# A change to a kernel

A Trainium2 kernel in raw Bass. Each change is traced through the code before it is run; then its result is given, and at the end why.

## The inputs

From the reference program:

~~~python
D_MODEL = 1024
BATCH = 1
SEQ = 512
DEPTH = 1
HEAD_DIM = 64
ROPE_THETA = 10000.0
EPS = 1e-6
ATTN_SCALE = HEAD_DIM ** -0.5
Q_BLOCK = 128
DSA_HEADS = 8
DSA_Q_RANK = 256
DSA_KV_RANK = 128
IDX_HEADS = 8
IDX_DIM = 64
IDX_SCALE = IDX_HEADS ** -0.5 * IDX_DIM ** -0.5
DSA_TOPK_MAX = 256
NSA_HEADS = 8
NSA_KV_HEADS = 2
NSA_GROUP = NSA_HEADS // NSA_KV_HEADS
CMP_BLOCK = 32
CMP_STRIDE = 16
SLC_BLOCK = 64
SLC_COUNT = 16
WINDOW = 512
FORCE_BONUS = 1e4
MIX_WIDTH = DSA_HEADS * HEAD_DIM + NSA_HEADS * HEAD_DIM
IN_SIZES = (DSA_Q_RANK, DSA_KV_RANK, IDX_DIM, IDX_HEADS,
            NSA_HEADS * HEAD_DIM, 3 * 2 * NSA_KV_HEADS * HEAD_DIM, NSA_HEADS * 3)
IN_WIDTH = sum(IN_SIZES)
MEM_LEN = 256
XATTN_HEADS = 4
XATTN_HEAD_DIM = 128
D_FF = 4 * D_MODEL
GRID_W = 64
CTX_LEN = 256
N_ADA = 6
HG_HEADS = 8
HG_DK = 128
HG_DV = 128
HG_CHUNK = 64
CONV_CH = 1024
CONV_K = 31
ATT_HEADS = 8
ATT_KV_HEADS = 4
ATT_GROUP = ATT_HEADS // ATT_KV_HEADS
HEAD_DIM_2 = 128
PEER_HEADS = 8
def setup_inputs(seed=0):
    out = dict(first_inputs(seed))
    for name, value in second_inputs(seed + 1).items():
        if name != "x":
            out[name + "_2"] = value
    return out
def setup_inputs(seed=0):
    import zlib
    import numpy as np
    out = dict(_drawn_inputs(seed))
    spreads = {}
    factors = {'dsa_ckv_g': 4.19,
     'dsa_qn_g': 6.202,
     'dsa_kn_g': 6.979,
     'nsa_qn_g': 6.222,
     'nsa_kn_g': 5.336,
     'norm2_g': 7.792,
     'mem_norm_g': 5.128,
     'xq_norm_g': 7.234,
     'xk_norm_g': 7.205,
     'norm3_g': 4.834,
     'conv_b_2': 60.778,
     'conv_ln_g_2': 19.187,
     'conv_ln_b_2': 19.49,
     'att_qn_g_2': 11.268}
    for name, (base, spread) in spreads.items():
        noise = np.random.default_rng([zlib.crc32(name.encode()), seed]).standard_normal(out[name].shape)
        drawn = base * np.exp(spread * noise) if base else spread * noise
        out[name] = __import__('jax').numpy.asarray(drawn.astype(out[name].dtype))
    for name, factor in factors.items():
        out[name] = (out[name] * factor).astype(out[name].dtype)
    return out
~~~

## The kernel

This version passes the check below. Parts that the changes do not touch are left out, as marked.

~~~python
from contextlib import ExitStack
import itertools
import numpy as np
import concourse.bass as bass
from concourse import mybir
F32 = mybir.dt.float32
U32 = mybir.dt.uint32
U8 = mybir.dt.uint8
ALU = mybir.AluOpType
ACT = mybir.ActivationFunctionType
AX = mybir.AxisListType.X
EPS = 1e-6
# ... lines 13 to 33 left out
    def step(self, *name):
        self.n += 1
        if name:
            self.named[name] = self.n
        return self.sem, 1
    def at(self, *name):
        return self.sem, self.named.get(name, 1) if not self.known else self.named[name]
# ... lines 41 to 54 left out
    P = property(lambda self: self.line("tensor"))
    A = property(lambda self: self.line("scalar"))
    V = property(lambda self: self.line("vector"))
# ... lines 58 to 65 left out
def drain(g, n):
    for _ in range(n):
        if next(g, 0) == 0:
            return
def build(nc, d, out):
    ctx = ExitStack()
    with ctx:
# ... lines 73 to 75 left out
        A = ctx.enter_context(nc.sbuf_tensor("arena", [128, NF], F32))
        LM = ctx.enter_context(nc.sbuf_tensor("lmask", [128, 15 * 128], U8))
        PS = ctx.enter_context(nc.psum_tensor("ps", [128, 8, 512], F32))
# ... lines 79 to 82 left out
        BANKS = tuple(range(8))
        user, turn, where = {}, {}, {}
        def bank(t, which, line, *name):
            k = turn.get(which, 0)
            turn[which] = k + 1
            b = which[k % len(which)]
            if b in user:
                t.wait_ge(*user[b][0].at(*user[b][1]))
            user[b] = (line, name)
            where[line, name] = b
            return b
        def held(line, *name):
            return where.get((line, name), 0)
        NSLOT = 3
        CTXP = (2, 4, 6, 3, 5, 7, 16, 17)
        ORDER = ([("w_in", c) for c in range(4)] + [("w_ada", c) for c in range(9)] + [("w_cmp", 0), ("w_cmp", 1)]
# ... lines 99 to 106 stand in the diff
        used = {}
        def panel(name, c=0):
            k = ORDER.index((name, c))
            n = 8 * 224 if (name, c) == ("w_in", 3) else 4096
            return A[:, (k % NSLOT) * 4096:(k % NSLOT) * 4096 + n]
        def w3(name, c=0, k=8):
            return panel(name, c).rearrange("p (k n) -> p k n", k=k)
        def loaded(name, c=0):
            k = ORDER.index((name, c))
            n = sum(ORDER[j][0] != "scratch" for j in range(k % NSLOT, k + 1, NSLOT))
            return slot_sem[k % NSLOT], 16 * n
        def done(name, c, line):
            used[name, c] = (line.sem, line.n)
        def before_slot(name, c=0):
            k = ORDER.index((name, c))
            return used.get(ORDER[k - NSLOT], (slot_sem[0], 1))
# ... lines 123 to 129 left out
        X = take(4096).rearrange("p (i n) -> p i n", i=4)
        HTf = take(4096)
        HT = HTf.rearrange("p (k n) -> p k n", k=8)
# ... lines 133 to 167 left out
        def trans_scalar(a, st, tag, dst, nt, nk=8, flip=0, g=None):
# ... lines 169 to 174 left out
        def trans_vector(v, st, tag, dst, nt, nk=8, flip=0, g=None):
# ... lines 176 to 183 left out
        def mm_tok(t, b, hT, nk, w, n, i):
            for k in range(nk):
                x = t.matmul(PS[:, b, 0:n], hT[:, k, i * 128:(i + 1) * 128], w[:, k, :], start=k == 0, stop=k == nk - 1)
            return x
# ... lines 188 to 213 left out
        def weights(s, first, last):
            for name, c in ORDER[first:last]:
# ... lines 216 to 220 left out
                s.dma_start(panel(name, c), d[name.rstrip("+")][c] if src is None else src
                            ).then_inc(slot_sem[ORDER.index((name, c)) % NSLOT], 16)
# ... lines 223 to 248 left out
        def proj_tensor(t):
            t.wait_ge(*n1.A.at("h", 7))
            t.wait_ge(*n1.V.at("h", 6))
            for c in range(4):
                n = proj_width(c)
                t.wait_ge(*loaded("w_in", c))
                for i in range(4):
                    f = 4 * c + i
                    b = bank(t, BANKS, pj.A if f % 2 else pj.V, "f", f)
                    mm_tok(t, b, HT, 8, w3("w_in", c), n, i).then_inc(*pj.P.step("f", f))
# ... lines 259 to 310 left out
            v.tensor_scalar(SS[:, 8:12], SS[:, 0:4], 1.0 / 256, EPS, ALU.mult, ALU.add).then_inc(*lp.V.step("va"))
# ... lines 312 to 685 left out
        s_cx, s_gl = sem("s_cx"), sem("s_gl")
# ... lines 687 to 834 left out
                        st.V.own(v).tensor_tensor(r[:, 3:4], u["part"], r[:, 3:4], ALU.mult).then_inc(*st.V.step())
# ... lines 836 to 1095 left out
        def xattn_tensor(t):
# ... lines 1097 to 1103 left out
            t.wait_ge(*loaded("w_xq"))
            for i in range(4):
                b = bank(t, BANKS, xa.A, "q", i)
                mm_tok(t, b, HT, 8, w3("w_xq"), 512, i).then_inc(*xa.P.step("q", i))
# ... lines 1108 to 1117 left out
        def xattn_scalar(a):
# ... lines 1119 to 1122 left out
            for i in range(4):
                a.wait_ge(*xa.P.at("q", i))
                a.activation(QX[:, i, :], PS[:, held(xa.A, "q", i), :], ACT.Copy).then_inc(*xa.A.step("q", i))
# ... lines 1126 to 1130 left out
        def xattn_gpsimd(g):
            for i in range(4):
                drain(head_norm_gpsimd(g, xa, i, 4, ST2), 10)
        def xattn_vector(v):
            for i in range(4):
                v.wait_ge(*xa.A.at("q", i))
                drain(head_norm_vector(v, xa, i, QX[:, i, :], 4, 128, pr("xqn"), SQf[:, 0:512], ST2), 10)
# ... lines 1138 to 1146 left out
        s_spill = sem("s_spill")
        def ffn_gpsimd(g):
# ... lines 1149 to 1152 left out
            g.dma_start(XS, X.rearrange("p i n -> p (i n)")).then_inc(s_spill, 16)
# ... lines 1154 to 1168 left out
        def ffn_tensor(t):
            wait_all(t, xo.V)
            for c in range(8):
                t.wait_ge(*loaded("w_ff_in", c))
                for a in range(4):
                    b = bank(t, BANKS, ff.A, "h", 4 * c + a)
                    mm_feat(t, b, HT, 8, w3("w_ff_in", c), a, 512).then_inc(*ff.P.step("h", 4 * c + a))
                done("w_ff_in", c, ff.P)
            t.wait_ge(*ff.V.at("h", 31))
            for c in range(2):
                for kk in range(4):
# ... lines 1180 to 1182 left out
                            modulated_tensor(t, X, 4, "mx", k)
                    t.wait_ge(*loaded("w_ff_out", 4 * c + kk))
# ... lines 1185 to 1195 left out
                modulated_tensor(t, X, 4, "mx", k)
# ... lines 1197 to 1204 left out
        def ffn_vector(v):
# ... lines 1206 to 1214 left out
            for k in range(4):
                modulated_vector(v, 4, HT, 0, "mx", k)
            add_x(1)
            for k in range(4, 8):
                modulated_vector(v, 4, HT, 0, "mx", k)
        top[0] = BASE
# ... lines 1221 to 1227 stand in the diff
        STG = A[:, NF - 1024:NF]
        asd = stage("aside")
        def aside_tensor(t):
            for j, f in enumerate(ASIDE):
                t.wait_ge(*loaded("w_in2", f))
                w = w3("w_in2", f)
                for i in range(4):
# ... lines 1235 to 1241 stand in the diff
                    x.then_inc(*asd.P.step(j, i))
                    done("w_in2", f, asd.P)
                    yield
        def aside_scalar(a):
            for j in range(NA):
                for i in range(4):
                    yield
                    if i % 2 == 0 and (i or j):
                        a.wait_ge(s_gd[j if i else j - 1], 16 if i else 32)
                    a.wait_ge(*asd.P.at(j, i))
                    a.activation(STG[:, 512 * (i % 2):512 * (i % 2) + 512], PS[:, held(asd.A, j, i), :], ACT.Copy
                                 ).then_inc(*asd.A.step(j, i))
                    yield
        def aside_gpsimd(g):
            for j in range(NA):
                for i in range(4):
                    yield
                    if i % 2:
                        g.wait_ge(*asd.A.at(j, i))
                        g.dma_start(GD[j, :, 512 * (i - 1):512 * (i + 1)], STG).then_inc(s_gd[j], 16)
                    yield
        Q, KF, KBk, BF, BB = [take(2048) for _ in range(5)]
        V = take(2048).rearrange("p (i n) -> p i n", i=4)
        TFo = top[0]
# ... lines 1266 to 1279 left out
        STf = A[:, TFo + 3072:TFo + 7168]
# ... lines 1281 to 1288 left out
        def c3(ap):
            return ap.rearrange("p (c t) -> p c t", t=128)
# ... lines 1291 to 1310 stand in the diff
                v.tensor_tensor(u[:, 15:527], u[:, 15:527], cv, ALU.mult).then_inc(*tap.V.step())
                tap.V.own(v).tensor_scalar(cv, u[:, 0:512], dw[:, k:k + 1], pr("cb")[:, k:k + 1], ALU.mult, ALU.add
                                           ).then_inc(*tap.V.step())
                yield
                for j in range(1, 31):
                    tap.V.own(v).scalar_tensor_tensor(out=cv, in0=u[:, j:j + 512], scalar=dw[:, 8 * j + k:8 * j + k + 1], in1=cv,
# ... lines 1317 to 1340 stand in the diff
            a.activation(lf, B, ACT.Abs).then_inc(*st.A.step())
            yield
# ... lines 1343 to 1370 left out
        class Beside:
            def __init__(self, *work):
                self.work = list(work)
            def steps(self, n):
                while n and self.work:
                    if next(self.work[0], 0) == 0:
                        self.work.pop(0)
                    else:
                        n -= 1
        LEVELS = [(dr, w) for dr in range(2) for w in (64, 32, 16, 8, 4, 2, 1)]
        ALLSTEPS = 10 ** 6
        def sides(ap, w):
            return ap.rearrange("p (n s t) -> p n s t", s=2, t=w)
        def hgrn_tensor(t, gq, fill):
# ... lines 1385 to 1389 left out
            t.wait_ge(*loaded("w_in2", gq))
            for f in range(4):
                b = bank(t, BANKS, st.V, "q", f)
                mm_feat(t, b, HT, 8, w3("w_in2", gq), f, 512).then_inc(*st.P.step("q", f))
            done("w_in2", gq, st.P)
            for dr in range(2):
                c = 2 + 2 * dr + gq
                t.wait_ge(*loaded("w_in2", c))
                for f in range(4):
                    b = bank(t, BANKS, st.A, "z", dr, f)
                    mm_feat(t, b, HT, 8, w3("w_in2", c), f, 512).then_inc(*st.P.step("z", dr, f))
                done("w_in2", c, st.P)
            c = 6 + gq
            t.wait_ge(*loaded("w_in2", c))
            for i in range(4):
# ... lines 1405 to 1412 stand in the diff
                nc_ = (2, 4)[part]
                n = 128 * nc_
                for dr in range(2):
                    t.wait_ge(*st.V.at("kd", part, dr))
                    for h in range(4):
                        fill(1 if gq == 0 else 0)
# ... lines 1419 to 1429 left out
            for hp in range(2):
                def blend(lv):
                    dr, w = LEVELS[lv]
                    W = sides(WL[lv % 4], w)[:, :, 1 - dr, :]
                    t.wait_ge(*st.V.at("wk", hp, lv))
                    for h in range(2):
# ... lines 1436 to 1440 left out
                        x.then_inc(*st.P.step("bl", hp, lv, h))
# ... lines 1442 to 1446 left out
                t.wait_ge(*st.V.at("dsum", hp))
                q2 = Q[:, 1024 * hp:1024 * hp + 1024]
                for h in range(2):
# ... lines 1450 to 1453 left out
                    x.then_inc(*st.P.step("dg", hp, h))
                t.wait_ge(*st.V.at("dg", hp, 1))
                t.wait_ge(*st.V.at("qf", hp))
                for h in range(2):
# ... lines 1458 to 1465 left out
                    x.then_inc(*st.P.step("o", hp, h))
                if hp == 0:
                    t.wait_ge(*st.A.at("o", 0, 1))
            c = 8 + gq
            t.wait_ge(*loaded("w_in2", c))
            for i in range(4):
                b = bank(t, BANKS, st.V, "g", i)
                mm_tok(t, b, HT, 8, w3("w_in2", c), 512, i).then_inc(*st.P.step("g", i))
            done("w_in2", c, st.P)
            t.wait_ge(*st.V.at("og", 3))
            trans_tensor(t, st, "ot", O3, 4, nk=4)
        def hgrn_scalar(a, gq, fill):
            st = hg[gq]
            if gq:
# ... lines 1480 to 1490 stand in the diff
                for f in range(4):
                    ps = PS[:, held(st.A, "z", dr, f), :]
# ... lines 1493 to 1514 stand in the diff
                    a.activation(el[dr], el[dr], ACT.Exp).then_inc(*st.A.step())
                    a.activation(kd[dr], kd[dr], ACT.Exp).then_inc(*st.A.step("kd", part, dr))
            for part in range(2):
                n = (256, 512)[part]
                for dr in range(2):
                    for h in range(4):
                        fill(1 if gq == 0 else 0)
                        a.wait_ge(*st.P.at("kt", part, dr, h))
                        a.activation(KDT[h % 2][:, 0:n], PS[:, held(st.A, "kt", part, dr, h), 0:n], ACT.Copy
                                     ).then_inc(*st.A.step("kt", part, dr, h))
            for hp in range(2):
                for lv in range(14):
# ... lines 1527 to 1532 stand in the diff
                for h in range(2):
                    hh = 2 * hp + h
                    a.wait_ge(*st.P.at("o", hp, h))
                    a.activation(O3[:, :, 128 * hh:128 * hh + 128], tiles(PS[:, held(st.A, "o", hp, h), :]), ACT.Copy
                                 ).then_inc(*st.A.step("o", hp, h))
            for i in range(4):
                a.wait_ge(*st.P.at("g", i))
                a.activation(KF[:, 512 * i:512 * i + 512], PS[:, held(st.V, "g", i), :], ACT.Sigmoid).then_inc(*st.A.step("g", i))
            if gq == 0:
                a.wait_ge(s_spill, 16)
            trans_scalar(a, st, "ot", OX2[:, 4 * gq:4 * gq + 4, :], 4, nk=4)
        def hgrn_gpsimd(g, gq, fill):
            st = hg[gq]
            if gq:
# ... lines 1547 to 1558 stand in the diff
            st = hg[gq]
            if gq:
# ... lines 1561 to 1579 stand in the diff
                beside.steps(ALLSTEPS)
            def decay(part, dr, B, kd, el):
                edge = 127 if dr == 0 else 0
# ... lines 1583 to 1587 left out
            def states(part, dr, el):
                nc_ = (2, 4)[part]
                order = list(range(nc_)) if dr == 0 else list(range(nc_))[::-1]
# ... lines 1591 to 1617 left out
            for hp in range(2):
                sl = slice(1024 * hp, 1024 * hp + 1024)
                q2, kd2, b2 = Q[:, sl], (KF[:, sl], KBk[:, sl]), (BF[:, sl], BB[:, sl])
# ... lines 1621 to 1626 stand in the diff
                    v.wait_ge(*st.A.at("we", hp, lv))
                    v.tensor_tensor(Wb[:, :, dr, :], Wb[:, :, dr, :], Kb[:, :, dr, :], ALU.mult).then_inc(*st.V.step())
                    v.tensor_tensor(Wb[:, :, 1 - dr, :], Wb[:, :, 1 - dr, :], Qb[:, :, 1 - dr, :], ALU.mult).then_inc(*st.V.step("wk", hp, lv))
                def settle(lv):
                    dr, w = LEVELS[lv]
                    m = sides(LM[:, 128 * lv:128 * lv + 128], w)[:, :, 1 - dr, :].unsqueeze(1).broadcast_to([128, 4, 64 // w, w])
                    for h in range(2):
                        o4 = P3[:, h, :, :].rearrange("p c (n s t) -> p c n s t", s=2, t=w)[:, :, :, 1 - dr, :]
                        d4 = PS[:, held(st.V, "set", hp, lv, h), 0:256].rearrange("p (c n t) -> p c n t", c=4, t=w)
                        v.wait_ge(*st.P.at("bl", hp, lv, h))
                        st.V.own(v).copy_predicated(o4, m, d4).then_inc(*st.V.step("set", hp, lv, h))
                for lv, (dr, w) in enumerate(LEVELS):
                    Wb, Bb = sides(WL[lv % 4], w), sides(b2[dr], w)
                    nb = 1024 // (2 * w)
                    ref = (Bb[:, :, 0, w - 1:w] if dr == 0 else Bb[:, :, 1, 0:1]).broadcast_to([128, nb, w])
                    if lv > 3:
                        v.wait_ge(*st.P.at("bl", hp, lv - 4, 1))
                    v.tensor_tensor(Wb[:, :, dr, :], ref, Bb[:, :, dr, :], ALU.subtract).then_inc(*st.V.step())
                    v.tensor_tensor(Wb[:, :, 1 - dr, :], Bb[:, :, 1 - dr, :], ref, ALU.subtract).then_inc(*st.V.step("wd", hp, lv))
                    if lv:
# ... lines 1647 to 1652 stand in the diff
                v.tensor_tensor(WL[0], kd2[0], kd2[1], ALU.add).then_inc(*st.V.step("dsum", hp))
                settle(13)
                m = LM[:, 128 * 14:128 * 15].unsqueeze(1).broadcast_to([128, 4, 128])
                for h in range(2):
                    v.wait_ge(*st.P.at("dg", hp, h))
                    st.V.own(v).copy_predicated(P3[:, h, :, :], m, c3(PS[:, held(st.V, "dg", hp, h), :])).then_inc(*st.V.step("dg", hp, h))
                v.wait_ge(*st.A.at("qf", hp))
                for j in range(2):
                    v.tensor_tensor(QFB[j], QFB[j], q2, ALU.mult).then_inc(*st.V.step("qf", hp))
# ... lines 1662 to 1669 left out
            if gq == 0:
                v.wait_ge(s_spill, 16)
# ... lines 1672 to 1680 left out
        MU, RSD, SGf = MSf[:, 0:512], MSf[:, 512:1024], MSf[:, 1024:3072]
        QAf, KAf, VAf = [take(n) for n in (4096, 3072, 3072)]
        STa = take(64)
        QA = QAf.rearrange("p (i n) -> p i n", i=4)
        KA, VA = [a_.rearrange("p (i n) -> p i n", i=6) for a_ in (KAf, VAf)]
        OX2f = X.rearrange("p i n -> p (i n)")
        TMPf = UPf[:, 0:4096]
        QT = CVf.rearrange("p (i h n) -> p i h n", i=4, h=8)
        KTT = MSf.rearrange("p (h n) -> p h n", h=4)
# ... lines 1690 to 1696 stand in the diff
                g.wait_ge(s_gd[4 + 2 * br + c], 32)
                g.dma_start(GATE[br][c], GD[4 + 2 * br + c]).then_inc(s_sg[c], 16)
        def merge_scalar(a, st, br):
            for c in range(2):
                a.wait_ge(s_sg[c], 16 * (br + 1))
                a.activation(GATE[br][c], GATE[br][c], ACT.Sigmoid).then_inc(*st.A.step("gate", br, c))
        def merge_tensor(t, st, br, src, hook=None):
            for c in range(2):
                t.wait_ge(*loaded(MERGE[br], c))
                for i in range(4):
                    b = bank(t, BANKS, st.V, "m", br, c, i)
                    mm_tok(t, b, src, 8, w3(MERGE[br], c), 512, i).then_inc(*st.P.step("m", br, c, i))
                done(MERGE[br], c, st.P)
        def merge_vector(v, st, br, hook=None):
            for c in range(2):
                g3 = GATE[br][c].rearrange("p (i n) -> p i n", i=4)
                v.wait_ge(*st.A.at("gate", br, c))
                for i in range(4):
                    o, ps = MIX[:, i, 512 * c:512 * c + 512], PS[:, held(st.V, "m", br, c, i), :]
                    v.wait_ge(*st.P.at("m", br, c, i))
                    if br == 0:
                        v.tensor_tensor(o, g3[:, i, :], ps, ALU.mult).then_inc(*st.V.step("m", br, c, i))
                    else:
                        v.tensor_tensor(g3[:, i, :], g3[:, i, :], ps, ALU.mult).then_inc(*st.V.step("m", br, c, i))
                        st.V.own(v).tensor_tensor(o, o, g3[:, i, :], ALU.add).then_inc(*st.V.step("mix", br, c, i))
                    if hook:
                        hook()
# ... lines 1724 to 1739 left out
        def conv_scalar(a):
# ... lines 1741 to 1750 left out
            for k in range(8):
                a.wait_ge(*mx.V.at("cn", k))
                a.activation(OX2[:, k, :], CV[:, k, :], ACT.Sigmoid).then_inc(*mx.A.step("cs", k))
# ... lines 1754 to 1757 left out
        def conv_vector(v):
            yield
            v.wait_ge(*mx.P.at("mu"))
            v.tensor_scalar(MU, PS[:, held(mx.V, "mu"), :], 1.0 / 1024, None, ALU.mult).then_inc(*mx.V.step("mu"))
            mx.V.own(v)
            for k in range(8):
                v.tensor_tensor(CV[:, k, :], CV[:, k, :], MU, ALU.subtract).then_inc(*mx.V.step("cd", k))
                if k % 4 == 3:
                    yield
            yield
            v.wait_ge(*mx.P.at("var"))
            v.tensor_scalar(RSD, PS[:, held(mx.V, "var"), :], 1.0 / 1024, EPS, ALU.mult, ALU.add).then_inc(*mx.V.step("var"))
            yield
            v.wait_ge(*mx.A.at("sqrt"))
            v.reciprocal(RSD, RSD).then_inc(*mx.V.step())
            for k in range(8):
                mx.V.own(v).tensor_tensor(CV[:, k, :], CV[:, k, :], RSD, ALU.mult).then_inc(*mx.V.step())
                mx.V.own(v).tensor_scalar(CV[:, k, :], CV[:, k, :], pr("clg")[:, k:k + 1], pr("clb")[:, k:k + 1], ALU.mult, ALU.add
                                          ).then_inc(*mx.V.step("cn", k))
                if k % 2:
                    yield
            for k in range(8):
                v.wait_ge(*mx.A.at("cs", k))
                v.tensor_tensor(CV[:, k, :], CV[:, k, :], OX2[:, k, :], ALU.mult).then_inc(*mx.V.step("cv", k))
                if k % 4 == 3:
                    yield
        def rope2(v, x, nh, i):
# ... lines 1785 to 1792 left out
            v.tensor_tensor(h, x1, cos, ALU.mult).then_inc(*mx.V.step())
            mx.V.own(v)
# ... lines 1795 to 1802 stand in the diff
                yield
            for i in range(4):
# ... lines 1805 to 1819 left out
        def mix_tensor(t):
            wait_all(t, hg[1].V, hg[1].A)
# ... lines 1822 to 1842 stand in the diff
            trans_tensor(t, mx, "kt", KA[:, 0:4, :], 4, nk=4)
            trans_tensor(t, mx, "kc", KA[:, 4:6, :], 2, nk=4)
            t.wait_ge(*mx.V.at("rope", 8, 3))
            trans_tensor(t, mx, "qt", QA, 4)
        def mix_scalar(a):
            wait_all(a, hg[1].V, hg[1].P)
            merge_scalar(a, mx, 0)
            norm = conv_scalar(a)
            a.wait_ge(*mx.P.at("m", 0, 1, 3))
# ... lines 1852 to 1868 stand in the diff
            trans_scalar(a, mx, "kc", KTT[:, :, 512:768], 2, nk=4)
            for h in range(1, 8, 2):
                a.wait_ge(*mx.P.at("qt", h))
# ... lines 1872 to 1885 stand in the diff
            merge_vector(v, mx, 1, lambda: drain(prep, 4))
            drain(prep, ALLSTEPS)
# ... lines 1888 to 1894 left out
        def mix_gpsimd(g):
            wait_all(g, hg[1].V, hg[1].A, hg[1].P)
            for k, n in ((0, 16), (1, 16), (2, 96)):
                g.wait_ge(s_cv[k], n)
# ... lines 1899 to 1904 stand in the diff
            for _ in range(8):
                made.append(1)
                drain(prep, 3)
            g.wait_ge(*mx.V.at("cv", 7))
            merge_gpsimd(g, 1)
            drain(prep, ALLSTEPS)
        SB3 = [QAf[:, 768 * j:768 * j + 768] for j in range(3)]
        RW3 = [QAf[:, 2304 + 8 * j:2312 + 8 * j] for j in range(4)]
        PT3 = [QAf[:, 2560 + 768 * j:3328 + 768 * j] for j in range(2)]
        OA = OX2f.rearrange("p (i n) -> p i n", i=4)
        a2 = stage("attn2")
        def o_a(qt, h):
            return lambda a, ps, ri: a.activation(OA[:, qt, 128 * h:128 * h + 128], ps, ACT.Copy, scale=ri)
        units3 = [dict(q=QT[:, qt, h, :], k=KTT[:, h // 2, :], S=768, mask=None, by="A", part=None,
                       v=[VA[:, a_, 128 * (h // 2):128 * (h // 2) + 128] for a_ in range(6)], out=o_a(qt, h))
# ... lines 1920 to 1959 left out
        def pairs_scalar(a, p, tag, dst):
            for g in range(len(pairs(p))):
                a.wait_ge(*tl.P.at(tag, p, g))
                a.activation(dst[:, 512 * g:512 * g + 512], PS[:, held(tl.A, tag, p, g), :], ACT.Copy).then_inc(*tl.A.step(tag, p, g))
# ... lines 1964 to 1974 left out
        def tail_tensor(t, p, asked):
# ... lines 1976 to 1978 left out
            for c in range(2):
                t.wait_ge(*loaded(w_name("w_at", p), c))
                for n, i in enumerate(P):
                    b = bank(t, PBANKS[p], tl.V, "m", p, c, i)
                    mm_tok(t, b, by_feature(AOT[p]), 8, w3(w_name("w_at", p), c), 512, n).then_inc(*tl.P.step("m", p, c, i))
# ... lines 1984 to 1987 left out
            yield from pairs_tensor(t, p, "mx", lambda i: MIX[:, i, :])
            for i in P:
                for c in range(2):
                    t.wait_ge(*loaded(w_name("w_o2", p), c))
                    b = bank(t, PBANKS[p], tl.V, "o", p, c, i)
                    mm_tok(t, b, by_feature(MXT[p]), 8, w3(w_name("w_o2", p), c), 512, P.index(i)).then_inc(*tl.P.step("o", p, c, i))
# ... lines 1994 to 2006 left out
            for c in range(4):
                t.wait_ge(*loaded(w_name("w_pq", p), c))
# ... lines 2009 to 2029 left out
        def tail_scalar(a, p, asked):
            P = PARTS[p]
            for i in P:
                a.wait_ge(s_gate[i], 32)
                a.activation(GATES[i], GATES[i], ACT.Sigmoid).then_inc(*tl.A.step("gate", i))
# ... lines 2035 to 2042 left out
            for i in P:
                for g in range(2):
                    a.wait_ge(*tl.P.at("ht", i, g))
                    a.activation(by_feature(HTT[p])[:, 4 * g:4 * g + 4, 128 * P.index(i):128 * P.index(i) + 128],
                                 tiles(PS[:, held(tl.A, "ht", i, g), :]), ACT.Copy).then_inc(*tl.A.step("ht", i, g))
                    yield
            yield from gap(p)
            for c in range(4):
                if p == 0:
                    a.wait_ge(*tl.P.at("q", p, c))
                    a.activation(QP0[c], PS[:, held(tl.A, "q", p, c), :], ACT.Copy).then_inc(*tl.A.step("q", p, c))
                    asked.append((p, c))
                    yield
                else:
                    for f in range(4 * c, 4 * c + 4):
                        a.wait_ge(*tl.P.at("q", p, f))
                        a.activation(QP1[f], PS[:, held(tl.A, "q", p, f), 0:384], ACT.Copy).then_inc(*tl.A.step("q", p, f))
# ... lines 2060 to 2328 left out
        def in_order(e, part, select, gather=lambda n: None, behind=1):
# ... lines 2330 to 2348 left out
            drain(others, ALLSTEPS)
# ... lines 2350 to 2363 left out
        def rows_scalar(a):
            for f in in_order(a, tail_scalar, lambda *x: select_scalar(a, *x)):
                if f:
                    tab, i, j = f
                    if tab == "pu" and j % BL == BL - 1:
                        a.wait_ge(*pe.V.at("poly", i, j // BL))
                        a.activation(T3, T3, ACT.Sigmoid, scale=2.0 * 0.7978845608028654).then_inc(*pe.A.step("gelu", i, j // BL))
                    if tab == "pv":
# ... lines 2372 to 2375 left out
                        a.activation(DG[n % 4], ID, ACT.Copy, scale=GS[i][:, j:j + 1]).then_inc(*pe.A.step("dg", n))
# ... lines 2377 to 2380 left out
        def rows_gpsimd(g):
# ... lines 2382 to 2406 left out
            for f in in_order(g, tail_gpsimd, select, gather):
# ... lines 2408 to 2411 left out
                if f == ("pv", 0, 24):
                    g.wait_ge(*tl.V.at("tt", 3))
                    g.wait_ge(*tl.P.at("ht", 3, 1))
                    for dst, r in zip((LATE[0], LATE[2], LATE[3], LATE[4], LATE[5]), (3, 4, 5, 6, 7)):
                        g.dma_start(dst, d["rows"][:, 1024 * r:1024 * r + 1024]).then_inc(s_late, 16)
# ... lines 2417 to 2465 left out
        def beside_attention(work):
            left = itertools.islice(work, FIRST + BESIDE)
            def f(j):
                if j >= HOOK:
                    drain(left, 4 if j < HOOK + FIRST // 4 else 2)
            return f
        FIRST = 2 * len(pairs(0)) + 2 + 2 + 4 + 2 + 4
        def tail_program_tensor(t):
# ... lines 2474 to 2476 left out
            drain(work, ALLSTEPS)
        def tail_program_scalar(a):
# ... lines 2479 to 2481 left out
            drain(work, ALLSTEPS)
        def tail_program_vector(v):
# ... lines 2484 to 2486 left out
            drain(work, ALLSTEPS)
        def tail_program_gpsimd(g):
            rows_load(g)
            drain(rows_gpsimd(g), ALLSTEPS)
        def tensor_program(t):
# ... lines 2492 to 2499 left out
            xattn_tensor(t)
            xo_tensor(t)
            ffn_tensor(t)
            aside = aside_tensor(t)
            for gq in range(2):
                part = itertools.islice(aside, 4 * NA)
                hgrn_tensor(t, gq, lambda n: drain(part, n))
            mix_tensor(t)
            tail_program_tensor(t)
        def scalar_program(a):
            norm1_scalar(a)
# ... lines 2511 to 2517 left out
            xattn_scalar(a)
            pn_scalar(a, xo)
            ffn_scalar(a)
            aside = aside_scalar(a)
            for gq in range(2):
                part = itertools.islice(aside, 4 * NA)
                hgrn_scalar(a, gq, lambda n: drain(part, n))
            mix_scalar(a)
            tail_program_scalar(a)
        def vector_program(v):
            norm1_vector(v)
# ... lines 2529 to 2533 left out
            pn_vector(v, ow, pr("n2"), HT)
            xattn_vector(v)
            pn_vector(v, xo, pr("n3"), HT)
# ... lines 2537 to 2541 left out
        def gpsimd_program(g):
# ... lines 2543 to 2549 left out
            drain(memory_gpsimd(g), 100)
            pn_gpsimd(g, ow)
            xattn_gpsimd(g)
            pn_gpsimd(g, xo)
            ffn_gpsimd(g)
            aside = aside_gpsimd(g)
            for gq in range(2):
                part = itertools.islice(aside, 4 * NA)
                hgrn_gpsimd(g, gq, lambda n: drain(part, n))
            mix_gpsimd(g)
            tail_program_gpsimd(g)
        def sync_program(s):
            first_loads(s)
# ... lines 2563 to 2695 left out
~~~

## The check

Each version is built for the chip and then run in the instruction-level simulator with its race detector on. The run must end, and the outputs must be finite and agree with the reference within bounds. A version can fail by a data race, a semaphore race, a deadlock, NaN or inf, wrong values, a read of memory that it has not written, or a refusal by the build. The simulator fills memory that was never written with NaN and refuses most reads of bytes that still belong to an earlier tile.

## Change 1, to the kernel above

~~~diff
--- before.py
+++ after.py
@@ -99,8 +99,8 @@
                  + [("w_ada", c) for c in range(9, 12)] + [("w_in2+", c) for c in CTXP] + [("scratch", 0), ("w_xk", 0), ("w_xv", 0), ("w_out", 0), ("w_out", 1),
                                                            ("w_xq", 0), ("w_xo", 0)]
                  + [("w_ff_in", c) for c in range(8)] + [("w_ff_out", c) for c in range(8)]
-                 + [("w_in2", c) for c in (0, 2, 4, 6, 12, 13, 10, 11, 18, 8, 1, 3, 5, 7, 19, 20, 21, 22, 23, 9)]
-                 + [("w_hg", 0), ("w_hg", 1)] + [("w_in2", c) for c in (16, 17, 14, 15)]
+                 + [("w_in2", c) for c in (0, 2, 4, 6, 12, 10, 13, 11, 18, 19, 8, 1, 3, 5, 7, 20, 21, 22, 23, 16, 17, 9)]
+                 + [("w_hg", 0), ("w_hg", 1)] + [("w_in2", c) for c in (14, 15)]
                  + [("w_cv", 0), ("w_cv", 1)]
                  + [(n + again, c) for again in ("", "+") for n, m in (("w_at", 2), ("w_o2", 2), ("w_pq", 4)) for c in range(m)])
         slot_sem = [sem(f"s_weights{i}") for i in range(NSLOT)]
@@ -1221,7 +1221,7 @@
         W0 = top[0]
         OX2 = X.rearrange("p i n -> p (i n)").rearrange("p (k n) -> p k n", k=8)
         LNT = -87.33654475055310898
-        ASIDE = [12, 13, 10, 11] + list(range(18, 24))
+        ASIDE = [12, 10, 13, 11] + list(range(18, 24)) + [16, 17]
         NA = len(ASIDE)
         GD = nc.dram_tensor("aside", (NA, 128, 2048), F32, kind="Internal").ap()
         s_gd = [sem(f"s_gd{j}") for j in range(NA)]
@@ -1235,7 +1235,7 @@
                     b = bank(t, (6, 7), asd.A, j, i)
                     il = slice(128 * i, 128 * i + 128)
                     for k in range(8):
-                        l, r = (w[:, k, il], HT[:, k, :]) if f < 18 else (HT[:, k, il], w[:, k, :])
+                        l, r = (w[:, k, il], HT[:, k, :]) if f < 16 else (HT[:, k, il], w[:, k, :])
                         x = t.matmul(PS[:, b, :], l, r, start=k == 0, stop=k == 7)
                         if k == 3:
                             yield
@@ -1291,20 +1291,23 @@
         CVD = nc.dram_tensor("conv", (128, 4096), F32, kind="Internal").ap()
         s_cv = [sem(f"s_cv{k}") for k in range(3)]
         s_tap = [sem(f"s_tap{k}") for k in range(6)]
-        TAPU = [A[:, TFo + 1054 * j:TFo + 1054 * j + 542] for j in range(6)]
-        TAPC = [A[:, TFo + 1054 * j + 542:TFo + 1054 * j + 1054] for j in range(6)]
+        TAPO = [NSLOT * 4096 + 2048] * 2 + [TFo + 1054 * j for j in range(6)]
+        TAPU = [A[:, o:o + 542] for o in TAPO]
+        TAPC = [A[:, o + 542:o + 1054] for o in TAPO]
         tap = stage("taps")
-        def taps_scalar(a):
-            for k in range(8):
+        def taps_scalar(a, tiles_):
+            for k in tiles_:
                 a.wait_ge(s_tap[k % 6], 32 * (k // 6 + 1))
-                a.activation(TAPC[k % 6], TAPC[k % 6], ACT.Sigmoid).then_inc(*tap.A.step("gate", k))
+                a.activation(TAPC[k], TAPC[k], ACT.Sigmoid).then_inc(*tap.A.step("gate", k))
                 for _ in range(31):
                     yield
-        def taps_vector(v):
+        def taps_vector(v, tiles_):
             dw = pr("dw")
-            for k in range(8):
-                u, cv = TAPU[k % 6], TAPC[k % 6]
-                if k < 6:
+            for k in tiles_:
+                u, cv = TAPU[k], TAPC[k]
+                if k == 0:
+                    v.wait_ge(s_spill, 16)
+                if k != 1:
                     v.memset(u[:, 0:15], 0.0).then_inc(*tap.V.step())
                     v.memset(u[:, 527:542], 0.0).then_inc(*tap.V.step())
                 v.wait_ge(*tap.A.at("gate", k))
@@ -1317,24 +1320,20 @@
                                                       op0=ALU.mult, op1=ALU.add).then_inc(*tap.V.step("conv", k))
                     yield
         def taps_fetch(g, k):
-            if k > 5:
-                g.wait_ge(s_cv[k - 6], 16)
-                g.wait_ge(*tap.V.at("conv", k - 6))
-            g.wait_ge(s_gd[k // 4], 32)
-            g.wait_ge(s_gd[2 + k // 4], 32)
+            if k == 0:
+                g.wait_ge(s_spill, 16)
+            if k == 1:
+                g.wait_ge(s_cv[0], 16)
+                g.wait_ge(*tap.V.at("conv", 0))
+            j = 2 * (k // 4)
+            g.wait_ge(s_gd[j], 32)
+            g.wait_ge(s_gd[j + 1], 32)
             cut = slice(512 * (k % 4), 512 * (k % 4) + 512)
-            g.dma_start(TAPC[k % 6], GD[k // 4, :, cut]).then_inc(s_tap[k % 6], 16)
-            g.dma_start(TAPU[k % 6][:, 15:527], GD[2 + k // 4, :, cut]).then_inc(s_tap[k % 6], 16)
+            g.dma_start(TAPC[k], GD[j, :, cut]).then_inc(s_tap[k % 6], 16)
+            g.dma_start(TAPU[k][:, 15:527], GD[j + 1, :, cut]).then_inc(s_tap[k % 6], 16)
         def taps_put(g, k):
             g.wait_ge(*tap.V.at("conv", k))
-            g.dma_start(CVD[:, 512 * k:512 * k + 512], TAPC[k % 6]).then_inc(s_cv[min(k, 2)], 16)
-        def taps_gpsimd(g):
-            for k in range(6):
-                taps_fetch(g, k)
-            for k in range(5):
-                taps_put(g, k)
-                if k < 2:
-                    taps_fetch(g, 6 + k)
+            g.dma_start(CVD[:, 512 * k:512 * k + 512], TAPC[k]).then_inc(s_cv[min(k, 2)], 16)
         def log_scalar(a, st, r):
             dr, part, B, lf = LOGS[r]
             a.wait_ge(*st.A.at("z", dr, 3) if part else st.A.at("zc", dr))
@@ -1405,8 +1404,7 @@
                 b = bank(t, BANKS, st.A, "v", i)
                 mm_tok(t, b, HT, 8, w3("w_in2", c), 512, i).then_inc(*st.P.step("v", i))
             done("w_in2", c, st.P)
-            if gq:
-                fill(16)
+            fill(20 if gq else 8)
             t.wait_ge(*st.A.at("v", 3))
             t.wait_ge(s_gl, 48 * (gq + 1))
             for part, kd, v3 in ((0, KDc, Vc3), (1, KDx, V)):
@@ -1480,11 +1478,11 @@
                 wait_all(a, hg[0].V, hg[0].P)
             else:
                 wait_all(a, ff.V, ff.P, xo.V)
-            beside = Beside(taps_scalar(a)) if gq else Beside()
+            beside = Beside(taps_scalar(a, range(2, 8))) if gq else Beside()
             for f in range(4):
                 a.wait_ge(*st.P.at("q", f))
                 a.activation(Q[:, 512 * f:512 * f + 512], PS[:, held(st.V, "q", f), :], ACT.Sigmoid).then_inc(*st.A.step("q", f))
-                beside.steps(10 if gq else 2)
+                beside.steps(8 if gq else 2)
             for dr, kk, zz, kkc, zzc in ((0, KF, BF, KFc, BFc), (1, KBk, BB, KBc, BBc)):
                 a.wait_ge(s_gl, 48 * (gq + 1))
                 a.activation(kkc, zzc, ACT.Sigmoid, scale=-1.0).then_inc(*st.A.step("zc", dr))
@@ -1493,22 +1491,25 @@
                     a.wait_ge(*st.P.at("z", dr, f))
                     a.activation(kk[:, 512 * f:512 * f + 512], ps, ACT.Sigmoid, scale=-1.0).then_inc(*st.A.step())
                     a.activation(zz[:, 512 * f:512 * f + 512], ps, ACT.Copy).then_inc(*st.A.step("z", dr, f))
-                    beside.steps(17 if gq else 4)
+                    beside.steps(13 if gq else 4)
                 if gq == 0:
                     beside.work += [log_scalar(a, st, 2 * dr), log_scalar(a, st, 2 * dr + 1)]
             for i in range(4):
                 a.wait_ge(*st.P.at("v", i))
                 a.activation(V[:, i, :], PS[:, held(st.A, "v", i), :], ACT.Copy).then_inc(*st.A.step("v", i))
-                beside.steps(15 if gq else 4)
-            beside.steps(ALLSTEPS)
+                beside.steps(12 if gq else 4)
             if gq:
-                fill(16)
+                beside.steps(ALLSTEPS)
+                fill(12)
                 a.wait_ge(*tap.V.end())
                 a.wait_ge(s_cv[0], 16)
                 a.wait_ge(s_cv[1], 16)
                 a.wait_ge(s_cv[2], 96)
                 beside.work += [log_scalar(a, st, r) for r in range(4)]
-                beside.steps(ALLSTEPS)
+            for _ in range(8):
+                beside.steps(4)
+                fill(1)
+            beside.steps(ALLSTEPS)
             for part, kd, el in ((0, KDc, ELc), (1, KDx, ELx)):
                 for dr in range(2):
                     a.wait_ge(*st.V.at("df", part, dr))
@@ -1527,6 +1528,8 @@
                     a.wait_ge(*st.V.at("wd", hp, lv))
                     a.activation(WL[lv % 4], WL[lv % 4], ACT.Exp).then_inc(*st.A.step("we", hp, lv))
                     fill(1)
+                    if gq == 0 and (hp, lv) in ((0, 0), (0, 13)):
+                        drain(taps_scalar(a, (lv // 13,)), 1)
                 a.wait_ge(*st.P.at("dg", hp, 1))
                 for j, B in enumerate((BF, BB)):
                     a.activation(QFB[j], B[:, 1024 * hp:1024 * hp + 1024], ACT.Exp).then_inc(*st.A.step("qf", hp))
@@ -1547,12 +1550,20 @@
                 wait_all(g, hg[0].V, hg[0].A, hg[0].P)
                 for c, dst in ((3, BFc), (5, BBc), (7, Vc)):
                     kept(g, c, dst)
-                taps_gpsimd(g)
-                fill(16)
-                for k in range(5, 8):
+                for k in range(2, 8):
+                    taps_fetch(g, k)
+                for k in range(2, 8):
                     taps_put(g, k)
-            fill(16 if gq == 0 else 0)
-            fill(28)
+                    fill((0, 0, 0, 2, 6, 40)[k - 2])
+            else:
+                fill(24)
+                taps_fetch(g, 0)
+                fill(11)
+                taps_put(g, 0)
+                taps_fetch(g, 1)
+                fill(13)
+                taps_put(g, 1)
+                fill(4)
             for _ in head_norm_gpsimd(g, st, "o", 16, STx):
                 pass
         def hgrn_vector(v, gq):
@@ -1561,19 +1572,19 @@
                 wait_all(v, hg[0].P, hg[0].A)
             else:
                 wait_all(v, ff.P, ff.A)
-            beside = Beside(taps_vector(v)) if gq else Beside()
+            beside = Beside(taps_vector(v, range(2, 8))) if gq else Beside()
             for f in range(4):
                 o = Q[:, 512 * f:512 * f + 512]
                 v.wait_ge(*st.A.at("q", f))
                 v.tensor_tensor(o, o, PS[:, held(st.V, "q", f), :], ALU.mult).then_inc(*st.V.step("q", f))
-                beside.steps(10 if gq else 2)
+                beside.steps(8 if gq else 2)
             for dr in range(2):
                 for f in range(4):
-                    beside.steps(17 if gq else 4)
+                    beside.steps(13 if gq else 4)
                 if gq == 0:
                     beside.work += [log_vector(v, st, 2 * dr), log_vector(v, st, 2 * dr + 1)]
             for i in range(4):
-                beside.steps(15 if gq else 4)
+                beside.steps(12 if gq else 4)
             beside.steps(ALLSTEPS)
             if gq:
                 beside.work += [log_vector(v, st, r) for r in range(4)]
@@ -1621,6 +1632,7 @@
                 if hp:
                     v.wait_ge(*st.P.at("o", 0, 1))
                 st.V.own(v).memset(PTf, 0.0).then_inc(*st.V.step())
+                conv = taps_vector(v, (hp,))
                 def weigh(lv):
                     dr, w = LEVELS[lv]
                     Wb, Kb, Qb = sides(WL[lv % 4], w), sides(kd2[dr], w), sides(q2, w)
@@ -1647,6 +1659,8 @@
                         weigh(lv - 1)
                     if lv > 2:
                         settle(lv - 3)
+                    if gq == 0 and 0 < lv < 12:
+                        drain(conv, 3)
                 weigh(13)
                 settle(11)
                 settle(12)
@@ -1690,7 +1704,7 @@
         s_cvl = sem("s_cvl")
         s_sg = [sem("s_sg0"), sem("s_sg1")]
         mx = stage("mix")
-        GATE = [(SGf, KAf[:, 0:2048]), (SGf, OX2f[:, 0:2048])]
+        GATE = [(SGf, QAf[:, 0:2048]), (SGf, OX2f[:, 0:2048])]
         MERGE = ("w_hg", "w_cv")
         def merge_gpsimd(g, br):
             for c in range(2):
@@ -1795,8 +1809,7 @@
             v.tensor_tensor(x0, e, f, ALU.subtract).then_inc(*mx.V.step())
             v.tensor_tensor(x1, g, h, ALU.add).then_inc(*mx.V.step("rope", nh, i))
         def prepare_vector(v, made):
-            v.wait_ge(*mx.A.at("ka", 3))
-            v.wait_ge(s_gl, 128)
+            v.wait_ge(s_gl, 160)
             yield from head_norm_vector(v, mx, "k", KAf, 24, 128, pr("akn"), TMPf[:, 0:3072], STa)
             for i in range(4):
                 rope2(v, KA[:, i, :], 4, i)
@@ -1822,21 +1835,15 @@
             merge_tensor(t, mx, 0, OX2)
             norm = conv_tensor(t)
             next(norm)
-            for tag, c in (("ka", 16), ("va", 17)):
-                t.wait_ge(*loaded("w_in2", c))
-                for i in range(4):
-                    b = bank(t, BANKS, mx.A, tag, i)
-                    mm_tok(t, b, HT, 8, w3("w_in2", c), 512, i).then_inc(*mx.P.step(tag, i))
-                    drain(norm, 1 + i % 2)
-                done("w_in2", c, mx.P)
-            drain(norm, ALLSTEPS)
             for i in range(4):
                 for c in range(2):
                     t.wait_ge(*loaded("w_in2", 14 + c))
                     b = bank(t, BANKS, mx.A, "qa", i, c)
                     mm_tok(t, b, HT, 8, w3("w_in2", 14 + c), 512, i).then_inc(*mx.P.step("qa", i, c))
                     done("w_in2", 14 + c, mx.P)
-            t.wait_ge(s_gl, 128)
+                    drain(norm, 1)
+            drain(norm, ALLSTEPS)
+            t.wait_ge(s_gl, 160)
             t.wait_ge(*mx.V.at("cv", 7))
             merge_tensor(t, mx, 1, CV)
             t.wait_ge(*mx.V.at("rope", 4, 3))
@@ -1852,17 +1859,13 @@
             next(norm)
             a.wait_ge(*mx.V.at("m", 0, 1, 3))
             a.wait_ge(s_gd[NA - 1], 32)
-            for tag, buf in (("ka", KA), ("va", VA)):
-                for i in range(4):
-                    a.wait_ge(*mx.P.at(tag, i))
-                    a.activation(buf[:, i, :], PS[:, held(mx.A, tag, i), :], ACT.Copy).then_inc(*mx.A.step(tag, i))
-                    drain(norm, 1 + i % 2)
-            drain(norm, ALLSTEPS)
             for i in range(4):
                 for c in range(2):
                     a.wait_ge(*mx.P.at("qa", i, c))
                     a.activation(QA[:, i, 512 * c:512 * c + 512], PS[:, held(mx.A, "qa", i, c), :], ACT.Copy
                                  ).then_inc(*mx.A.step("qa", i, c))
+                    drain(norm, 1)
+            drain(norm, ALLSTEPS)
             merge_scalar(a, mx, 1)
             a.wait_ge(*mx.V.at("mix", 1, 1, 3))
             trans_scalar(a, mx, "kt", KTT[:, :, 0:512], 4, nk=4)
@@ -1872,14 +1875,10 @@
                 a.activation(QT[:, :, h, :], tiles(PS[:, held(mx.A, "qt", h), :]), ACT.Copy, scale=128 ** -0.5).then_inc(*mx.A.step("qt", h))
         def mix_vector(v):
             wait_all(v, hg[1].P, hg[1].A)
-            merge_vector(v, mx, 0)
-            norm = conv_vector(v)
-            next(norm)
-            for _ in range(12):
-                drain(norm, 1)
-            drain(norm, ALLSTEPS)
             made = []
             prep = prepare_vector(v, made)
+            merge_vector(v, mx, 0, lambda: drain(prep, 1))
+            drain(conv_vector(v), ALLSTEPS)
             for _ in range(8):
                 made.append(1)
                 drain(prep, 3)
@@ -1899,6 +1898,9 @@
             g.dma_start(CVf, CVD).then_inc(s_cvl, 16)
             kept(g, 16, KAf[:, 2048:3072])
             kept(g, 17, VAf[:, 2048:3072])
+            for j, dst in ((NA - 2, KAf), (NA - 1, VAf)):
+                g.wait_ge(s_gd[j], 32)
+                g.dma_start(dst[:, 0:2048], GD[j]).then_inc(s_gl, 16)
             merge_gpsimd(g, 0)
             made = []
             prep = prepare_gpsimd(g, made)
~~~

### Trace

1. Hunks in order.
 - `ORDER`: 10 and 19 move earlier; 16 and 17 move in front of 9. The length stays 26 (20+2+4 before, 22+2+2 after).
 - `ASIDE` grows from 10 to 12 entries, so `NA`, `GD` and `s_gd` grow. The operand test becomes `f < 16`.
 - `TAPO`: tiles 0 and 1 share one buffer at 14336; tiles 2..7 sit at `TFo`. `taps_*` take a tile list; fetch and put are reindexed.
 - `fill` counts change on tensor, scalar and gpsimd. Tiles 0 and 1 run inside the gq=0 levels.
 - `GATE[0][1]` moves from `KAf` to `QAf`. K and V come from `GD` by DMA on `s_gl`, with waits of 160. The `ka`/`va` matmuls go. `prep` is hooked into merge 0.

2. Weight order. Each generator has 8 yields per panel, and `islice(aside, 4 * NA)` gives 48 per gq, so six panels each.
 - Tensor gq=0: 8 + 16 + the level fills. Scalar gq=0 prints 8 + 16 + 28 = 52, capped at 48.
 - Tensor use is 0,2,4,6, then 12,10,13,11,18,19, then 8; gq=1 is 1,3,5,7, then 20,21,22,23,16,17, then 9. This is exactly `ORDER`, followed by `w_hg` and 14, 15. Tensor's level fill lines are left out, but scalar's printed `fill(1)` is their partner.
 - gq=1: scalar 12+8+28 = 48; gpsimd 2+6+40 = 48; tensor 20 plus levels. A panel waits only for the third earlier one, always used earlier.

3. Does the reordered aside still pair gate and value? `j = 2 * (k // 4)` reads `GD[0]`=12 with `GD[1]`=10, and `GD[2]`=13 with `GD[3]`=11, the old pairs. Panels 18..23 stay at 4..9, so `s_gd[4 + 2 * br + c]` holds. Panels 16 and 17 get `(HT[:, k, il], w[:, k, :])`, which is `mm_tok`'s layout; 512 columns per i match `KA[:, i, :]`.

4. Do tiles 0 and 1 hit live data? 14336 is 12288+2048. The take lines before `X` are left out, so `X`'s start is not printed; the new `s_spill` waits fit its upper half, 14336..15390. On that reading gq=0's `OX2[:, 0:4, :]` occupies 12288..14336 and is disjoint. gq=1's `OX2[:, 4:8, :]` overlaps, but scalar first waits `s_cv[0]` and `s_cv[1]` at 16. The memset waits `s_spill`, and vector has waited `ff.P` and `ff.A`.

5. Tile 1 skips its pad memsets. Tile 0 set columns 0:15 and 527:542 of the same buffer; later writes touch only 15:527, so the pads stay zero. `taps_fetch(g, 1)` waits `s_cv[0]` 16 and `conv` 0, so the old tile is both consumed and stored.

6. Semaphore levels. `s_tap[0]` gets 32 for tile 0 and 64 by tile 6; the wait `32 * (k // 6 + 1)` agrees, and tile 6 is fetched long after gate 0 (gpsimd waited `conv` 0). `s_tap[1]` is alike. `s_cv[2]` gets six puts, 96.

7. Deadlock in gq=0? gpsimd does steps 1..24 (panels 0..2), then fetch 0, which needs `s_gd[0]` and `s_gd[1]` at 32, both done by step 16.
 - Scalar has 24 steps after the kt loop; at (0,0) step 25 is an empty half, then gate 0. Vector asks for gate 0 at lv=1, after giving `wd` 0.
 - gpsimd then does 25..35 and waits `conv` 0. Tile 0 has 31 yields; vector drains 3 at lv 1..11, 33, so it ends at lv=11.
 - Scalar's first need of gpsimd step 36 is tile (4,2), step 38, at lv=13 (`s_gd[4]` 16). Of scalar's steps, vector's lv=11 needs only `we` 10. Step 34, lv=9, needs `s_gd[3]` 32, given at step 32. There is no cycle.
 - Gate 1 at (0,13) needs fetch 1, whose `s_gd[2]` and `s_gd[3]` are complete. gpsimd then does 36..48 with no wait of its own on vector, and put 1 waits only on `conv` 1.

8. Deadlock in gq=1? Scalar finishes all gates by `beside.steps(ALLSTEPS)`, then `fill(12)`. Its step 10 needs `s_gd[6]` at 32, gpsimd step 8. gpsimd gives 2 after put 5 and 6 after put 6; neither needs put 7. Scalar then waits `s_cv[2]` 96, which put 7 gives. Step 14 needs gpsimd step 12, inside `fill(40)`. Tensor's 20 steps need scalar evacuations two tiles back, at most step 16; scalar reaches 12, then 13..20 among the logs. It closes, since the logs run on scalar and vector ahead of tensor's kt work.

9. Buffers in mix. `QAf[:, 0:2048]` receives gate 1. Scalar's `qa` writes follow `a.wait_ge(*mx.V.at("m", 0, 1, 3))`, so the gate has been read.
 Could the new DMAs hit `STG`, the last 1024 columns? `KAf` is followed by `VAf` (3072) and `STa` (64), so it ends at least 3136 before `NF`; `QAf` lies lower still. `VAf[:, 0:2048]` is issued after `s_gd[NA - 1]` 32. `STa`, used by prep, follows `s_gl` 160, which contains that wait. These DMAs come after `wait_all(g, hg[1]...)` and the `s_cv` waits.

10. `s_gl`: 96 awaited in hgrn, 32 from the two `kept` loads in mix, 32 new: 160. All printed waits of 128 became 160. The Trainium skill's DMA page says only the full count proves landing, and 160 is the full count. `VA`'s readers come after tensor's 160 wait.

11. The `ka` wait vanished; does `prep` at merge 0 still have its order? K is guarded by `s_gl` 160. gpsimd issues those loads and the merge 0 gates before its own prep, then drains 24 steps, so vector's head norm gets its partner. Its scratch `TMPf` is `UPf`; `conv_scalar`'s square buffer is left out, but anything scalar writes after a `cd` step follows the earlier `mx.V` steps.
 A hazard: a `qa` wait in a hook before `m 0 1 3` would block scalar's `qa`. The eighth hook comes after that step; seven precede it. Head norm and four ropes of K come first, and the yield counts inside head norm are left out. The printed lines show no early `qa` wait.

12. Tensor and scalar both drain `norm` once after each of eight `qa` tiles, then to the end, so they keep pace. Eight `qa` tiles replace the eight `ka`/`va` tiles in the bank rotation, each evacuated by scalar in the same order.

13. No fault follows from the printed lines. The riskiest new access is the tile 0/1 buffer in spilled `X`, closed by `s_spill` 16 before use and by scalar's `s_cv[0]` and `s_cv[1]` waits before reuse. The prep hook's step count remains the main doubt. The forecast is a pass.

Verdict before the run: it passes the check (chance of passing: 75 in 100).

### Result

The version passed the check. It also gave the right result on a Trainium2 chip.

## Why change 1 passed

A near version deadlocked:

~~~text
DeadlockException: Deadlock detected!
simulate(): machine quiescent with 19 timeline(s) still parked — deadlock:
  core 0 I-10410: parked on SemWait { wait: SyncWait { sync_type: semaphore, id: 216, ant_name: Some("aside_tensor"), wait_mode: sem_ge_imm, wait_value: Some(25), wait_reg: None }, receive_overhead_ns: 8 }
  core 0 I-15517: parked on SemWait { wait: SyncWait { sync_type: semaphore, id: 214, ant_name: Some("hgrn0_scalar"), wait_mode: sem_ge_imm, wait_value: Some(93), wait_reg: None }, receive_overhead_ns: 7 }
[cut]
~~~

From that version to this one:

~~~diff
--- before.py
+++ after.py
@@ -1405,5 +1405,5 @@
                 mm_tok(t, b, HT, 8, w3("w_in2", c), 512, i).then_inc(*st.P.step("v", i))
             done("w_in2", c, st.P)
-            fill(16 if gq else 8)
+            fill(20 if gq else 8)
             t.wait_ge(*st.A.at("v", 3))
             t.wait_ge(s_gl, 48 * (gq + 1))
@@ -1501,5 +1501,5 @@
             if gq:
                 beside.steps(ALLSTEPS)
-                fill(8)
+                fill(12)
                 a.wait_ge(*tap.V.end())
                 a.wait_ge(s_cv[0], 16)
@@ -1555,5 +1555,5 @@
                 for k in range(2, 8):
                     taps_put(g, k)
-                    fill((0, 0, 0, 2, 6, 36)[k - 2])
+                    fill((0, 0, 0, 2, 6, 40)[k - 2])
             else:
                 fill(24)
@@ -2505,5 +2505,5 @@
             aside = aside_tensor(t)
             for gq in range(2):
-                part = itertools.islice(aside, (52, 44)[gq])
+                part = itertools.islice(aside, 4 * NA)
                 hgrn_tensor(t, gq, lambda n: drain(part, n))
             mix_tensor(t)
@@ -2523,5 +2523,5 @@
             aside = aside_scalar(a)
             for gq in range(2):
-                part = itertools.islice(aside, (52, 44)[gq])
+                part = itertools.islice(aside, 4 * NA)
                 hgrn_scalar(a, gq, lambda n: drain(part, n))
             mix_scalar(a)
@@ -2557,5 +2557,5 @@
             aside = aside_gpsimd(g)
             for gq in range(2):
-                part = itertools.islice(aside, (52, 44)[gq])
+                part = itertools.islice(aside, 4 * NA)
                 hgrn_gpsimd(g, gq, lambda n: drain(part, n))
             mix_gpsimd(g)
~~~

The place most easily broken is the split of the aside work against `ORDER`. Six panels (12, 10, 13, 11, 18, 19) stand before 8, and panel 20 stands after 8, 1, 3, 5, 7. `before_slot` names `ORDER[k - NSLOT]`, so with `NSLOT = 3` panel 20 takes the slot of panel 3, which the tensor program reads only in gq=1.

The line that keeps this right is `itertools.islice(aside, 4 * NA)`. With `NA` 12 it gives 48 steps per gq, at 8 per panel exactly six panels.

The near version's first quota was 52, which reaches the first two tiles of panel 20 in gq=0. Scalar then waits `asd.P.at(6, 0)`, tile 6·4+1 = 25: the message's `aside_tensor` wait of 25. By the printed fills that is scalar step 50, at hp=1, lv=11. Tensor likely stood at `t.wait_ge(*loaded("w_in2", f))` for panel 20, whose load needs panel 3 used in gq=1, behind the same program. The `hgrn0_scalar` wait of 93 is likely a follower.

The fills 20, 12 and 40 spend the four steps moved to gq=1: scalar 12+8+28 = 48, gpsimd 2+6+40 = 48.

The rule comes from the code; the message shows the wait. This version also gave the right result on a chip; the near version on a chip is not run.

The trace in hindsight. Step 2 decided it: six panels per gq, matched with `ORDER` and the three-slot rule, the very count that the near version broke. The counts of steps 7 and 8 recount correctly. One statement of step 7 is false: for tile 1, `j = 2 * (k // 4)` is 0, so fetch 1 waits `s_gd[0]` and `s_gd[1]`, not `s_gd[2]` and `s_gd[3]`. Both are complete by gpsimd step 16, so the conclusion of step 7 stands. Step 2 left tensor's level fills to unprinted lines, step 4 rested on the unprinted start of `X`, and step 11 on the unprinted yields of head norm. The pass shows that the prep hook does not block `qa` and that the tile 0 and 1 buffer does no harm in the tested run.

To carry over. When side work on several engines is split between stages by step quotas, convert each quota to whole weight panels and check that no panel's load waits for a slot whose last use comes in a later stage of the same program.
